# A change to a kernel

A Trainium2 kernel in Tile. Each change is traced through the code before it is run; then its result is given, and at the end why.

## The inputs

From the reference program:

~~~python
D_MODEL = 1024
BATCH = 1
SEQ = 512
DEPTH = 1
HEAD_DIM = 64
Q_BLOCK = 128
A_HEADS = 4
A_PATTERNS = ((128, 1), (512, 4), (2048, 16))
A_GROUPS = 3
A_WIDTH = A_HEADS * HEAD_DIM
B_HEADS = 4
B_WIDTH = B_HEADS * HEAD_DIM
IDX_HEADS = 4
IDX_DIM = 64
TOPK_MAX = 256
C_HEADS = 4
C_WIDTH = C_HEADS * HEAD_DIM
C_LORA_W = 32
C_LORA_A = 32
C_LORA_G = 64
C_LORA_V = 16
C_IN = 3 * C_WIDTH + C_LORA_W + C_LORA_A + C_LORA_G
C_GN_EPS = 64e-5
D_HEADS = 4
D_INNER = D_HEADS * HEAD_DIM
D_GROUPS = 2
D_STATE = 64
D_CONV = 4
D_CHUNK = 128
D_XBC = D_INNER + 2 * D_GROUPS * D_STATE
D_NORM_EPS = 1e-5
N_BRANCH = 4
BRANCH_WIDTH = 256
N_EXPERT_GROUPS = 4
EXPERTS_PER_GROUP = 8
N_EXPERTS = N_EXPERT_GROUPS * EXPERTS_PER_GROUP
TOP_K_EXPERTS = 2
D_EXPERT = 512
MOE_BLOCK = 128
LN_EPS = 1e-5
DEEPNORM_ALPHA = (2 * DEPTH) ** 0.25
DEEPNORM_BETA = (8 * DEPTH) ** -0.25
IN_WIDTH = sum(size for _, size in IN_SEGMENTS)
kernel_name = 'hybrid_gated_dilated_dsa_rwkv7_ssd_hiermoe'
~~~

The reference program's inputs, by name, type and shape:

~~~text
x: float32 [1, 512, 1024]
w_in: float32 [1, 1024, 9160]
c_mu: float32 [1, 896]
c_w0: float32 [1, 256]
c_w2: float32 [1, 32, 256]
c_a0: float32 [1, 256]
c_a2: float32 [1, 32, 256]
c_g2: float32 [1, 64, 256]
c_kk: float32 [1, 256]
c_ka: float32 [1, 256]
c_rk: float32 [1, 4, 64]
c_gn_w: float32 [1, 256]
c_gn_b: float32 [1, 256]
c_v0: float32 [0, 256]
c_v1: float32 [0, 256, 16]
c_v2: float32 [0, 16, 256]
d_conv_w: float32 [1, 4, 512]
d_conv_b: float32 [1, 512]
d_dt_bias: float32 [1, 4]
d_a_log: float32 [1, 4]
d_skip: float32 [1, 4]
d_norm_w: float32 [1, 256]
w_branch: float32 [1, 4, 256, 1024]
w_out: float32 [1, 1024, 1024]
ln1_g: float32 [1, 1024]
ln1_b: float32 [1, 1024]
r_group: float32 [1, 1024, 4]
r_group_b: float32 [1, 4]
r_expert: float32 [1, 1024, 32]
r_expert_b: float32 [1, 32]
e_gate: float32 [1, 32, 1024, 512]
e_up: float32 [1, 32, 1024, 512]
e_down: float32 [1, 32, 512, 1024]
ln2_g: float32 [1, 1024]
ln2_b: float32 [1, 1024]
~~~

## The kernel

This version passes the check below. Parts that the changes do not touch are left out, as marked.

~~~python
import math
from contextlib import ExitStack, nullcontext
import concourse.bass as bass
import concourse.tile as tile
from concourse import mybir
F32 = mybir.dt.float32
F32R = mybir.dt.float32r
BF16 = mybir.dt.bfloat16
I32 = mybir.dt.int32
U32 = mybir.dt.uint32
AF = mybir.ActivationFunctionType
OP = mybir.AluOpType
AX = mybir.AxisListType
PSUM = bass.MemoryType.PSUM
P = 128
T = 512
DM = 1024
# ... lines 18 to 30 left out
def setup_consts(K, tmp):
    nc, tc = K.nc, K.tc
    c = K.const
    K.zero = c.tile([P, 1], F32, name="zero")
# ... lines 35 to 39 left out
    K.eps = c.tile([P, 1], F32, name="eps")
    nc.gpsimd.memset(K.eps, LN_EPS)
    K.diff = K.wst.tile([P, P], F32, name="diff")
    nc.vector.tensor_copy(K.diff, it)
    K.ident = c.tile([P, P], F32, name="ident")
    nc.vector.tensor_scalar(K.ident, K.diff, 0.0, None, op0=OP.is_equal)
    K.tri = K.wst.tile([P, P], F32, name="tri")
    nc.vector.tensor_scalar(K.tri, K.diff, 0.0, None, op0=OP.is_ge)
def load_params(K, prm, tmp):
# ... lines 49 to 52 left out
    K.off = {}
    o = 0
    for i, (name, r) in enumerate(PARAM_ROWS):
        K.off[name] = o
# ... lines 57 to 60 left out
    nc.tensor.transpose(ps, raw, K.ident)
    K.col = tmp.tile([P, P], F32, name="pcol")
    nc.vector.tensor_copy(K.col, ps)
    K.half = tmp.tile([P, P], F32, name="phalf")
    nc.vector.tensor_scalar(K.half, ps, 0.5, None, op0=OP.mult)
# ... lines 66 to 68 left out
    K.pc = pc
    K.omu = tmp.tile([P, 7], F32, name="omu")
    nc.vector.tensor_scalar(K.omu, K.col[:, K.off["mu"]:K.off["mu"] + 7], -1.0, 1.0, op0=OP.mult, op1=OP.add)
    yield
def c_consts(K, sb):
    nc = K.nc
    V = nc.vector
    K.bd1 = sb.tile([P, P], F32, name="bd1")
# ... lines 77 to 79 left out
    K.bdm = sb.tile([P, P], F32, name="bdm")
    V.tensor_scalar(K.bdm, K.bd1, 1.0 / 64, None, op0=OP.mult)
    K.hs = sb.tile([P, 2], F32, name="hs")
    V.memset(K.hs, 0.0)
    V.memset(K.hs[0:64, 0:1], 1.0)
    V.memset(K.hs[64:128, 1:2], 1.0)
    K.mA = sb.tile([P, 2, P], F32, name="mA")
    V.tensor_scalar(K.mA[:, 0, :], K.diff, 0.0, None, op0=OP.is_gt)
    V.tensor_scalar(K.mA[:, 1, :], K.diff, 0.0, None, op0=OP.is_ge)
    V.tensor_tensor(K.mA, K.mA, K.bd1[:, None, :].to_broadcast([P, 2, P]), op=OP.mult)
    K.one = sb.tile([P, P], F32, name="one")
    V.memset(K.one, 1.0)
    K.rst = sb.tile([P, HT], F32, name="rst")
    nc.gpsimd.memset(K.rst, 1.0)
    nc.gpsimd.memset(K.rst.rearrange("p (c s) -> p c s", s=CCH)[:, :, 0:1], 0.0)
    with K.tc.tile_pool(name="ctmp", bufs=1, side="right", reuse_waits="tile") as tp:
# ... lines 96 to 107 left out
        K.lm = sb.tile([P, 2, P], F32, name="lm")
# ... lines 109 to 113 left out
        K.m16 = sb.tile([P, 8], F32, name="m16")
# ... lines 115 to 117 left out
    V = K.nc.vector
    i = pool.tile(list(x.shape), I32, name=name + "i")
    t = pool.tile(list(x.shape), F32, name=name + "t")
    V.tensor_scalar(i, x.bitcast(I32), 1, None, op0=OP.logical_shift_right)
# ... lines 122 to 125 left out
        V.tensor_tensor(t, y, y, op=OP.mult)
        V.tensor_tensor(t, t, x, op=OP.mult)
        V.scalar_tensor_tensor(y, t, 1.5, y, op0=OP.add, op1=OP.mult)
    return y
def head_scale(K, w, PB, nr):
    nc = K.nc
    nrb = w()
    nc.scalar.copy(nrb.rearrange("p (b h s) -> p (b h) s", h=2, s=64),
                   nr.rearrange("p b h -> p (b h)").unsqueeze(2).to_broadcast([P, 4, 64]))
    pn2 = PB()
    for b in range(2):
        nc.tensor.matmul(pn2[:, b * P:(b + 1) * P], nrb[:, b * P:(b + 1) * P], K.ident, start=True, stop=True)
    return pn2
def inverse16(K, AB, X, Y):
    nc = K.nc
    V, G = nc.vector, nc.gpsimd
    wk = K.cwk
    m = K.m16[:, :, None].to_broadcast([P, 8, 16])
# ... lines 144 to 158 left out
    for t in range(1, 16):
        tt = tmp.rearrange("p a b -> p (a b)")[:, 0:t * t].rearrange("p (j s) -> p j s", s=t)
        V.tensor_tensor(tt, xy[:, 0, 0:t, 0:t].rearrange("p s j -> p j s"),
                        bk[:, 0:t, t].unsqueeze(1).to_broadcast([32, t, t]), op=OP.mult)
# ... lines 163 to 169 left out
    for j, dst in enumerate((X, Y)):
        for u in range(4):
            G.tensor_tensor(dst[:, u, :].rearrange("p (b s) -> p b s", s=16),
                            xc[:, j, u].unsqueeze(1).to_broadcast([P, 8, 16]), m, op=OP.mult)
def branch_c(K, ct, hf, z, r, k, v, wl, state, emit):
    nc, tc = K.nc, K.tc
    V, G, A, TE = nc.vector, nc.gpsimd, nc.scalar, nc.tensor
# ... lines 177 to 182 left out
    PB = lambda: ps1.tile([P, HT], F32, name="c1")
# ... lines 184 to 189 left out
    A.activation(lw, pw, AF.Tanh, scale=0.5, bias=K.pc("w0", ct, half=True))
    V.tensor_scalar(lw, lw, C1, C1, op0=OP.mult, op1=OP.add)
# ... lines 192 to 194 left out
    A.activation(a, pa, AF.Tanh, scale=0.5, bias=K.pc("a0", ct, half=True))
    L = w()
    V.tensor_tensor_scan(L, K.rst, lw, 0.0, op0=OP.mult, op1=OP.add)
    lx = lw
    G.tensor_tensor(lx, L, lw, op=OP.subtract)
    A.activation(lx, lx, AF.Exp)
    pi = w()
    A.activation(pi, L, AF.Exp, scale=-1.0)
# ... lines 203 to 210 left out
    for b in range(2):
        TE.matmul(pn[:, b, :], sq[:, b * P:(b + 1) * P], K.hs, start=True, stop=True)
# ... lines 213 to 218 left out
    V.scalar_tensor_tensor(km, km, 1.0, k, op0=OP.add, op1=OP.mult)
# ... lines 220 to 222 left out
    TE.matmul(pbn, K.bd1, rkm, start=True, stop=True)
    bon = wk.tile([P, HT], F32, name="bon", bufs=2)
    V.tensor_tensor(bon, v, pbn, op=OP.mult)
# ... lines 226 to 231 left out
    V.scalar_tensor_tensor(bt, a, 1.0, kk, op0=OP.add, op1=OP.mult)
    G.tensor_tensor(bt, bt, pi, op=OP.mult)
    kt = km
    V.tensor_tensor(kt, km, pi, op=OP.mult)
    mA = K.mA.rearrange("p a t -> p (a t)")[:, None, :].to_broadcast([P, 2, 2 * P])
    AB, AK = [], []
    for src, dst, nm in ((bt, AB, "AB"), (kt, AK, "AK")):
# ... lines 239 to 241 left out
        end = prod(0, 0)
        for h, b in ((1, 0), (0, 1), (1, 1)):
            with tc.issue_after(end.ins):
                end = prod(h, b)
        for h in range(2):
            m_ = wk.tile([P, 2, 2, P], F32, name=f"{nm}{h}", bufs=K.cu_bufs)
            V.tensor_tensor(m_.rearrange("p b a t -> p b (a t)"), ps[h], mA, op=OP.mult)
            dst.append(m_)
    RW = wk.tile([P, 2, 2, 2, 64], F32, name="RW", bufs=K.cu_bufs)
    nat = wk.tile([P, 2, 3, P], F32, name="nat", bufs=K.cu_bufs)
    for b in range(2):
        bs_ = slice(b * P, b * P + P)
        pt = P4()
        for j, src in enumerate((ar[:, b, 0, :], bt[:, bs_], kt[:, bs_], v[:, bs_])):
            TE.transpose(pt[:, j, :], src, K.ident)
        A.copy(RW[:, b, :, 0, :], pt[:, 0, :].rearrange("p (h j) -> p h j", h=2))
        A.copy(nat[:, b], pt[:, 1:4, :])
    PB = lambda: ps2.tile([P, HT], F32, name="c2")
# ... lines 260 to 265 left out
    for lv in range(2):
        ps = P4()
        for u, (h, b) in enumerate(hb):
            TE.matmul(ps[:, u, :], AB[h][:, b, 0, :], X[:, u, :], start=True, stop=True)
        V.tensor_tensor(U, ps, K.lm[:, lv, None, :].to_broadcast([P, 4, P]), op=OP.mult)
# ... lines 271 to 275 left out
        pv = P4()
        for u in range(4):
            TE.matmul(pv[:, u, :], U[:, u, :], Y[:, u, :], start=True, stop=True)
        V.tensor_tensor(Y, Y, pv, op=OP.add)
# ... lines 280 to 285 left out
    for u, (h, b) in enumerate(hb):
# ... lines 287 to 354 left out
    pg = PB()
    TE.matmul(pg, wl[64:128, ct, :], z[64:128], start=True, stop=True)
    g = w()
    A.copy(g, pg)
# ... lines 359 to 361 left out
    TE.matmul(pm, K.bdm, y, start=True, stop=True)
    V.tensor_tensor(y, y, pm, op=OP.subtract)
# ... lines 364 to 366 left out
    for b in range(2):
        TE.matmul(pn[:, b, :], sq[:, b * P:(b + 1) * P], K.hs, start=True, stop=True)
# ... lines 369 to 371 left out
    V.tensor_tensor(y, y, pn2, op=OP.mult)
# ... lines 373 to 376 left out
def branch_d(K, xb, z, dt4, prm, emit):
    nc, tc = K.nc, K.tc
    V, G, A, TE = nc.vector, nc.gpsimd, nc.scalar, nc.tensor
    psb = K.psb
    with ExitStack() as st:
# ... lines 382 to 384 left out
        for i, n in enumerate(("dtb", "alog", "skip")):
            nc.scalar.dma_start(out=rows[:, i, :], in_=prm[n].rearrange("(o h) -> o h", o=1).to_broadcast([P, 4]))
# ... lines 387 to 389 left out
        V.tensor_tensor(v, dt4, rows[:, 0:1, :].to_broadcast([P, 4, 4]), op=OP.add)
# ... lines 391 to 394 left out
        V.tensor_scalar(u, e, 1.0, None, op0=OP.add)
# ... lines 396 to 399 left out
        V.tensor_scalar(mz, u, 0.0, None, op0=OP.is_equal)
        V.tensor_tensor(u, u, mz, op=OP.add)
        V.reciprocal(u, u)
        V.tensor_tensor(l, l, u, op=OP.mult)
        V.tensor_tensor(l, l, mz, op=OP.add)
        V.tensor_tensor(l, l, e, op=OP.mult)
        dt = sb.tile([P, 4, 4], F32, name="dt")
        V.scalar_tensor_tensor(dt, v, 0.0, l, op0=OP.max, op1=OP.add)
        da = sb.tile([P, 4, 4], F32, name="da")
        V.scalar_tensor_tensor(da, dt, -1.0, nea[:, None, :].to_broadcast([P, 4, 4]), op0=OP.mult, op1=OP.mult)
# ... lines 410 to 420 left out
        A.activation(yn, z, AF.Tanh, scale=0.5)
        V.scalar_tensor_tensor(z, yn, 1.0, z, op0=OP.add, op1=OP.mult)
# ... lines 423 to 427 left out
        for i, m in enumerate((K.tri, K.one)):
# ... lines 429 to 433 left out
        V.tensor_tensor(ecs[:, 1], pcc[:, 1], cc, op=OP.subtract)
# ... lines 435 to 437 left out
        for c in range(NB):
            cs = slice(c * P, c * P + P)
            pt = psb.tile([P, 3, P], F32, name="pb")
            for i in range(3):
                TE.transpose(pt[:, i, :], xc[:, i, cs], K.ident)
# ... lines 443 to 447 left out
            G.tensor_tensor(xd, hv(xs), dt[:, c, :].unsqueeze(2).to_broadcast([P, 4, 64]), op=OP.mult)
            pr = psb.tile([P, 4, P], F32, name="pb")
            for h in range(4):
                TE.matmul(pr[:, h, :], da[:, c, h:h + 1].to_broadcast([P, P]), K.tri, start=True, stop=True)
            cr = wk.tile([P, 4, P], F32, name="dcr", bufs=1)
            A.copy(cr, pr)
            dec = wk.tile([P, 4, P], F32, name="ddg")
            for h in range(4):
                V.tensor_scalar(dec[:, h, :], cr[:, h, :], cc[:, c, h:h + 1], 0.0, op0=OP.subtract, op1=OP.min)
            A.activation(dec, dec, AF.Exp)
            ec = ecs[:, :, c, :]
            pg = psb.tile([P, 4, P], F32, name="pb")
            pg1 = psb.tile([P, 4, P], F32, name="pb")
            for g, t_ in ((0, pg), (1, pg1)):
# ... lines 462 to 464 left out
            V.tensor_tensor(gm[:, 0], pg[:, 0], K.tri, op=OP.mult)
            V.tensor_tensor(gm[:, 1], pg1[:, 0], K.tri, op=OP.mult)
            for g in range(2):
                V.tensor_tensor(dec[:, 2 * g:2 * g + 2], dec[:, 2 * g:2 * g + 2],
                                gm[:, g:g + 1, :].to_broadcast([P, 2, P]), op=OP.mult)
# ... lines 470 to 473 left out
            G.tensor_tensor(y, hv(xs), rows[:, 2, :].unsqueeze(2).to_broadcast([P, 4, 64]), op=OP.mult)
            V.tensor_tensor(y, y, py, op=OP.add)
            if c > 0:
# ... lines 477 to 479 left out
                V.tensor_tensor(yo, po, ec[:, 0, :].unsqueeze(2).to_broadcast([P, 4, 64]), op=OP.mult)
                V.tensor_tensor(y, y, yo, op=OP.add)
            if c < NB - 1:
                G.tensor_tensor(xd, xd, ec[:, 1, :].unsqueeze(2).to_broadcast([P, 4, 64]), op=OP.mult)
# ... lines 484 to 500 left out
        V.tensor_tensor(yg, yg, ss.rearrange("p b g -> p (b g)").unsqueeze(2).to_broadcast([P, 8, P]), op=OP.mult)
        for ct in range(2):
            pt = psb.tile([P, T], F32, name="pb")
            for c in range(NB):
                TE.transpose(pt[:, c * P:c * P + P], yn[:, c, ct * P:ct * P + P], K.ident)
# ... lines 506 to 508 left out
def branch_b(K, st, q, k, v, iq, ik, iw, emit):
    nc, tc = K.nc, K.tc
    V, G, A, TE = nc.vector, nc.gpsimd, nc.scalar, nc.tensor
    psb = K.psb
    MARK, OUT = -3.4e38, -3.0e38
# ... lines 514 to 516 left out
    V.tensor_scalar(cau, K.diff, 0.0, OUT, op0=OP.is_gt, op1=OP.mult)
    cau2 = sb.tile([P, P], F32, name="cau2")
    V.tensor_scalar(cau2, K.diff, 0.0, NEG, op0=OP.is_gt, op1=OP.mult)
    bias = [cau2, None, None, None]
    for i in range(1, NB):
        n = P * (i + 1)
        qs = slice(i * P, i * P + P)
        acc = wk.tile([P, T], F32, name="acc", bufs=1)
        for h in range(4):
# ... lines 526 to 530 left out
            if h == 0:
                V.tensor_scalar(acc[:, :n], r[:, :n], iw[:, i, h:h + 1], 0.0, op0=OP.mult, op1=OP.add)
            else:
                V.scalar_tensor_tensor(acc[:, :n], r[:, :n], iw[:, i, h:h + 1], acc[:, :n],
                                       op0=OP.mult, op1=OP.add)
        G.tensor_tensor(acc[:, n - P:n], acc[:, n - P:n], cau, op=OP.add)
        w2 = wk.tile([P, T], F32, name="wk2", bufs=1)
        src, dst = acc, w2
# ... lines 539 to 547 left out
    for i in range(NB):
# ... lines 549 to 554 left out
        for h in range(4):
# ... lines 556 to 564 left out
            for j in range(i + 1):
                TE.transpose(pt[:, j * P:j * P + P], s[:, j * P:j * P + P], K.ident)
# ... lines 567 to 573 left out
        V.tensor_tensor(o, po, ls.unsqueeze(2).to_broadcast([P, 4, 64]), op=OP.mult)
        pt = psb.tile([P, 2, P], F32, name="pb")
        for ct in range(2):
            TE.transpose(pt[:, ct, :], o[:, 2 * ct:2 * ct + 2, :].rearrange("p h q -> p (h q)"), K.ident)
# ... lines 578 to 582 left out
    V = nc.vector
# ... lines 584 to 608 left out
def branch_a(K, st, q, k, v1, v2, v3, emit):
    nc, tc = K.nc, K.tc
    V, G, A, TE = nc.vector, nc.gpsimd, nc.scalar, nc.tensor
# ... lines 612 to 616 left out
    for i in range(NB):
# ... lines 618 to 629 left out
        for h in range(4):
# ... lines 631 to 647 left out
            for j in range(nj):
                TE.transpose(pt[:, j, :], s[:, j * P:j * P + P], K.ident)
            TE.transpose(pt[0:nk, 2, :], s[:, o2:o2 + nk], K.ident)
            TE.transpose(pt[0:nk, 3, :], s[:, o3:o3 + nk], K.ident)
# ... lines 652 to 662 left out
        V.reciprocal(ls, ls)
        o = wk.tile([P, 4, 64], F32, name="ao")
        V.tensor_tensor(o, po, ls.unsqueeze(2).to_broadcast([P, 4, 64]), op=OP.mult)
        pt = psb.tile([P, 2, P], F32, name="pb")
        for ct in range(2):
            TE.transpose(pt[:, ct, :], o[:, 2 * ct:2 * ct + 2, :].rearrange("p h q -> p (h q)"), K.ident)
            A.copy(oT[ct][:, i * P:i * P + P].rearrange("p (w r) -> p r w", r=4),
                   pt[:, ct, :].rearrange("p (r w) -> p r w", r=4))
    for ct in range(2):
        emit(ct, oT[ct])
NE = 32
DE = 512
CAP = 64
NS = 4
ND = NE - NS
TILES = (((14, 32), (15, 32), (16, 32), (17, 32)), ((2, 64), (3, 64)), ((4, 64), (5, 64)), ((0, 96), (27, 32)),
         ((6, 64), (7, 64)), ((8, 64), (9, 64)), ((18, 32), (19, 32), (20, 32), (21, 32)), ((1, 96), (26, 32)),
         ((10, 64), (11, 64)), ((22, 32), (23, 32), (24, 32), (25, 32)), ((12, 64), (13, 64)))
RESIDUAL = (2, 6)
NL = 8 + NE
FAR = 3e38
HALF = 2048
# ... lines 685 to 691 stand in the diff
    K.gb = K.wst.tile([P, 2, NL], F32, name="gbw")
    for j, n in enumerate(("lg", "lb")):
        ps = K.psb.tile([P, NL], F32, name="pb")
        for k in range(8):
            TE.matmul(ps, K.pc(n, k).to_broadcast([P, P]), wr[:, k, :], start=k == 0, stop=k == 7)
        if j:
            V.tensor_tensor(K.gb[:, 1], ps, rb, op=OP.add)
        else:
            V.tensor_copy(K.gb[:, 0], ps)
    o = K.off["lg"]
    V.tensor_tensor(wr, wr, K.col[:, o:o + 8].unsqueeze(2).to_broadcast([P, 8, NL]), op=OP.mult)
def router_product(K, x1, wr, b, k0, n, pl):
    TE = K.nc.tensor
    pt = K.psr.tile([P, n, P], F32, name="pr")
    for i in range(n):
        kt = k0 + i
        TE.transpose(pt[:, i, :], x1[:, b, kt * P:kt * P + P], K.ident)
    xt = K.rwk.tile([P, n, P], F32, name="rxt", bufs=2)
    K.nc.scalar.copy(xt, pt)
    def rest():
        for i in range(n):
            TE.matmul(pl, xt[:, i, :], wr[:, k0 + i, :], start=False, stop=k0 + i == 7, skip_group_check=True)
    return rest
def route_tiles(K, R):
    V, TE = K.nc.vector, K.nc.tensor
    keep = K.rsb
# ... lines 718 to 728 left out
    z = K.zero.to_broadcast([P, P])
# ... lines 730 to 733 left out
    R.pp = ps[:, 4 * NL:].rearrange("p (b n) -> p b n", n=NE)
def choose(K, R, b):
    nc = K.nc
    V, TE = nc.vector, nc.tensor
# ... lines 738 to 741 left out
        V.match_replace(out=out, in_to_replace=R.m8[:, i, b, :], in_values=vals, imm_value=-FAR)
# ... lines 743 to 746 left out
    V.scalar_tensor_tensor(e0.rearrange("p (g e) -> p g e", g=4), g[:, 0:4].unsqueeze(2).to_broadcast([P, 4, 8]), NEG,
# ... lines 748 to 754 left out
    for q in (b, NB)[:1 + (b == NB - 1)]:
        for c in range(b + 1):
            TE.matmul(R.pp[:, q, :], K.trib if c == q else K.oneb, R.ohs[:, c, :], start=False, stop=c == b,
                      skip_group_check=True)
    st = sb.tile([P, 2, NS], F32, name="rst", bufs=2)
    p_ = R.pp[:, b, 0:NS]
# ... lines 761 to 763 left out
    V.tensor_tensor(R.st[:, b, :, 0:NS], R.oh[:, :, b, 0:NS], st[:, 0:1].to_broadcast([P, 2, NS]), op=OP.mult)
    V.tensor_reduce(R.sl0[:, :, b], R.st[:, b], axis=AX.X, op=OP.add)
    yield
    V.tensor_copy(R.pos[:, b:b + 1 + (b == NB - 1), :], R.pp[:, b:b + 1 + (b == NB - 1), :])
    yield
def gates(K, R):
    V, A = K.nc.vector, K.nc.scalar
    sb = K.rwk
    s4 = lambda n: sb.tile([P, 4], F32, name=n)
    bc = lambda t, n: t.unsqueeze(2).to_broadcast([P, 4, n])
# ... lines 774 to 776 left out
    V.tensor_tensor(ge, gl, bc(gm, 4), op=OP.subtract)
    A.activation(ge, ge, AF.Exp)
    gs = s4("rgs")
    V.tensor_reduce(gs, ge, axis=AX.X, op=OP.add)
    e2 = s4("re2")
    V.tensor_tensor(e2, m2, m1, op=OP.subtract)
    A.activation(e2, e2, AF.Exp)
    den = s4("rden")
    V.scalar_tensor_tensor(den, e2, 1.0, gs, op0=OP.add, op1=OP.mult)
    R.g = [K.rsb.tile([P, 4], F32, name=f"rgt{j}") for j in range(2)]
    V.reciprocal(R.g[0], den)
    V.tensor_tensor(R.g[1], R.g[0], e2, op=OP.mult)
def at_place(K, R, sq, places=slice(0, ND)):
    K.nc.vector.tensor_tensor(sq, R.rank[:, None, :].to_broadcast(sq.shape),
                              K.plan[:, 0, places].unsqueeze(2).to_broadcast(sq.shape), op=OP.is_equal)
def load_order(K, R):
    V = K.nc.vector
    sb, keep = K.rwk, K.rsb
    ds_ = slice(NS, NE)
    key = sb.tile([P, ND], F32, name="rkey")
    V.scalar_tensor_tensor(key, R.pos[:, 4, ds_], float(NE), K.iof[:, ds_], op0=OP.mult, op1=OP.subtract)
# ... lines 798 to 800 left out
    for h in (slice(0, nh), slice(nh, ND)):
        V.tensor_tensor(sq, key[:, None, :].to_broadcast([P, nh, ND]), key[:, h].unsqueeze(2).to_broadcast([P, nh, ND]),
                        op=OP.is_gt)
        V.tensor_reduce(R.rank[:, h], sq, axis=AX.X, op=OP.add)
    for h in (slice(0, nh), slice(nh, ND)):
        at_place(K, R, sq, h)
        V.tensor_tensor(sq, sq, K.iof[:, None, ds_].to_broadcast([P, nh, ND]), op=OP.mult)
        V.tensor_reduce(key[:, h], sq, axis=AX.X, op=OP.add)
    R.order = keep.tile([P, ND], I32, name="rord")
    K.oend = V.tensor_copy(R.order, key).ins
def router(K, R):
    nc = K.nc
    V, G, A = nc.vector, nc.gpsimd, nc.scalar
    sb, keep = K.rwk, K.rsb
# ... lines 815 to 824 left out
    for o, h in ((key, slice(0, nh)), (k2, slice(nh, ND))):
        at_place(K, R, sq, h)
        V.tensor_tensor(sq, sq, K.plan[:, 1, h].unsqueeze(2).to_broadcast([P, nh, ND]), op=OP.mult)
        V.tensor_reduce(o, sq.rearrange("p q e -> p e q"), axis=AX.X, op=OP.add)
    V.tensor_tensor(key, key, k2, op=OP.add)
# ... lines 830 to 834 left out
    V.tensor_scalar(ki[1], ki[0], 8, None, op0=OP.logical_shift_right)
    V.tensor_scalar(ki[2], ki[0], 255, None, op0=OP.bitwise_and)
    V.tensor_copy(base[:, ds_], ki[1])
    V.tensor_copy(cap[:, ds_], ki[2])
    slots, left = sb.tile([P, 4, NE], F32, name="rslots"), sb.tile([P, 4, NE], F32, name="rleft")
    V.tensor_tensor(slots, pos[:, 0:4, :], base[:, None, :].to_broadcast([P, 4, NE]), op=OP.add)
    V.tensor_tensor(left, pos[:, 0:4, :], cap[:, None, :].to_broadcast([P, 4, NE]), op=OP.subtract)
    w3 = sb.tile([P, 4, NE], F32, name="rw3")
    R.slot, lf = [], []
    for j in range(2):
        sl = keep.tile([P, 4], F32, name=f"rsl{j}")
        l_, ov = s4(f"rlf{j}"), s4(f"rov{j}")
        V.tensor_tensor(w3, OH[j], left, op=OP.mult)
        V.tensor_reduce(l_, w3, axis=AX.X, op=OP.add)
        V.tensor_tensor(w3, OH[j], slots, op=OP.mult)
        V.tensor_reduce(sl, w3, axis=AX.X, op=OP.add)
        V.tensor_scalar(ov, l_, 0.0, 1e6, op0=OP.is_ge, op1=OP.mult)
        V.tensor_tensor(sl, sl, ov, op=OP.add)
        R.slot.append(sl)
        lf.append((l_, ov))
    nbk, over = row("rnbk"), row("rover")
    V.tensor_tensor(over, cnt, cap, op=OP.subtract)
    o8 = sb.tile([P, NE, 8], F32, name="ro8", tag="rsq", bufs=1, padded_shape=[P, ND * ND // 16, 8])
    V.tensor_tensor(o8, over.unsqueeze(2).to_broadcast([P, NE, 8]), K.thr[:, None, :].to_broadcast([P, NE, 8]),
                    op=OP.is_gt)
    V.tensor_reduce(nbk, o8, axis=AX.X, op=OP.add)
# ... lines 861 to 863 left out
    V.tensor_tensor_scan(R.bend, one, nbk, 0.0, op0=OP.mult, op1=OP.add)
    ob = row("rob")
    V.tensor_tensor(ob, R.bend, nbk, op=OP.subtract)
    R.oslot = []
    for j in range(2):
        l_, ov = lf[j]
        oj = keep.tile([P, 4], F32, name=f"ro{j}")
        V.tensor_tensor(w3, OH[j], ob[:, None, :].to_broadcast([P, 4, NE]), op=OP.mult)
        V.tensor_reduce(oj, w3, axis=AX.X, op=OP.add)
        V.scalar_tensor_tensor(oj, oj, float(P), l_, op0=OP.mult, op1=OP.add)
        V.scalar_tensor_tensor(oj, ov, -1e6, oj, op0=OP.add, op1=OP.add)
        R.oslot.append(oj)
def onehots(K, s, base, D, bs=range(NB)):
    V = K.nc.vector
    n = D.shape[2]
    sj = []
    for j in range(2):
        sj.append(s[j])
# ... lines 882 to 889 left out
def slot_gates(K, sj, g, c):
    V = K.nc.vector
# ... lines 892 to 894 left out
    for b in range(NB):
# ... lines 896 to 899 left out
        K.gend = V.tensor_tensor(G, G, t, op=OP.add).ins
        o.append(G)
    return o
class Gather:
    def __init__(self, K, xh, xl, D, pool=None):
        self.K, self.xh, self.xl, self.D = K, xh, xl, D
# ... lines 906 to 908 left out
        self.pool = pool or K.psm
    def part(self, h, b):
        TE, D, per = self.K.nc.tensor, self.D, self.per
# ... lines 912 to 920 left out
    def evac(self, h, xe):
        K = self.K
        for i in range(self.per):
# ... lines 924 to 927 left out
            else:
                self.end = K.nc.vector.tensor_scalar(xe[:, k, :], self.ps[h][:, i, :], g, b, op0=OP.mult, op1=OP.add)
# ... lines 930 to 934 left out
def expert_block(K, xe, gts, w, ex, out_acc, parts=((0, T), (T, DM)), done=None, spare=None, mid={}, fill=(),
                 first=False):
    nc, tc = K.nc, K.tc
    V, G, A, TE = nc.vector, nc.gpsimd, nc.scalar, nc.tensor
    psm, wk = K.psm, K.mwk
    pg = psm.tile([P, T], F32, name="pg", bufs=1)
    pu = psm.tile([P, T], F32, name="pu", bufs=1)
    for kind, ps in ((0, pg), (1, pu)):
        for kt in range(8):
            for e, c in ex:
                end = TE.matmul(ps[c, :], xe[:, kt, c], w(e, kind, kt, 0, T), start=kt == 0, stop=kt == 7,
                                skip_group_check=True)
            for f_ in mid.get((kind, kt), ()):
                with tc.issue_after(end.ins):
                    f_()
    h = wk.tile([P, T], F32, name="hh", tag="hh", bufs=1)
    K.send = A.activation(h, pg, AF.Silu).ins
    K.hend = V.tensor_tensor(h, h, pu, op=OP.mult).ins
    for f_ in fill[0:1]:
        f_(end.ins)
    pt = psm.tile([P, 4, P], F32, name="pm")
    for f in range(4):
        end = TE.transpose(pt[:, f, :], h[:, f::4], K.ident)
    hT = wk.tile([P, 4, P], F32, name="hT", tag="hh", bufs=1)
    A.copy(hT, pt)
    for f_ in fill[1:2]:
        f_(end.ins)
    pt = psm.tile([P, 4, P], F32, name="pm")
    for b, g in enumerate(gts):
        TE.transpose(pt[:, b, :], g, K.ident)
    DT = wk.tile([P, 4, P], F32R, name="DT", bufs=1)
    dg = wk.tile([P, 1], F32, name="dg", bufs=2)
    V.tensor_reduce(dg, pt, axis=AX.XY, op=OP.add)
    V.tensor_scalar(DT, pt, 0.0, None, op0=OP.not_equal)
    py = [psm.tile([P, T], F32, name="py", bufs=2) for _ in range(2)]
    at = lambda c0, c1: py[c0 // T][:, c0 % T:(c1 - 1) % T + 1]
# ... lines 971 to 974 left out
    def halves(c0, c1):
        if spare is not None:
            yh, yl = (spare[1][:, j * DM + c0:j * DM + c1] for j in range(2))
        else:
            yh, yl = (K.mwk2.tile([P, c1 - c0], F32R, name=n, tag=n, bufs=1, padded_shape=[P, T]) for n in ("yh", "yl"))
        K.yend = A.activation(yh, at(c0, c1), AF.Copy, scale=dg).ins
        V.scalar_tensor_tensor(yl, at(c0, c1), dg, yh.bitcast(F32), op0=OP.mult, op1=OP.subtract)
        return yh, yl
    def combine(i, c0, c1, yh, yl):
        for b in range(NB):
            ps = psm.tile([P, c1 - c0], F32, name="pm", padded_shape=[P, T])
            TE.matmul(ps, DT[:, b, :], yh, start=True, stop=False)
            end = TE.matmul(ps, DT[:, b, :], yl, start=False, stop=True)
# ... lines 988 to 990 left out
            elif spare is not None and (b, i) in POOLED:
                s = spare[0][:, POOLED.index((b, i)) % 8, 0:c1 - c0]
# ... lines 993 to 996 left out
            if done is not None:
                done(b, i)
        return end.ins
    if done is None:
# ... lines 1001 to 1004 left out
        return [lambda i=i, c=c: combine(i, *c, *ys[i]) for i, c in enumerate(parts)]
    ys = {}
    cend = end.ins
    for s in SEQ if spare is not None else ("p0", "c0", "p1", "c1"):
        i = int(s[1])
        c = parts[i]
        with tc.issue_after(cend) if s == "p1" else nullcontext():
# ... lines 1012 to 1017 left out
def split(K, hi, lo, src, eng):
# ... lines 1019 to 1023 left out
    nc.vector.tensor_tensor(lo, src, hi.bitcast(F32), op=OP.subtract)
def moe(K, xh, xl, out_acc, R, d0, residual, rest, load, load_rows, load_cols, small, last, ews):
    nc, tc = K.nc, K.tc
    V, G, A, TE = nc.vector, nc.gpsimd, nc.scalar, nc.tensor
# ... lines 1028 to 1030 left out
    tiles = [((2 * i, CAP), (2 * i + 1, CAP)) for i in range(NS // 2)] + list(TILES)
    nt = len(tiles)
    def strips(t):
        w_ = min(n_ for _, n_ in t)
        o = []
        for i, (_, n_) in enumerate(t):
            for _ in range(n_ // w_):
                o.append((i, slice(w_ * len(o), w_ * len(o) + w_)))
# ... lines 1039 to 1044 left out
    def rows(q, D, after):
        xe = K.mwk.tile([P, 8, min(2, nt - 2 * q) * P], F32, name="xe", tag="xe", bufs=1, padded_shape=[P, 8, 2 * P])
        if q:
            with tc.issue_after(after):
# ... lines 1049 to 1053 left out
    def slot(j, shape, dt, name):
        return ews[j].tile(shape, dt, name=name, tag=f"w{j}", padded_shape=[P, HALF // math.prod(shape[2:]), *shape[2:]])
    def overflow():
        sb = K.osb
        st = sb.tile([P, 8], F32, name="ost")
        for j in range(2):
            V.tensor_copy(st[:, 4 * j:4 * j + 4], R.oslot[j])
        vv = sb.tile([P, 2], F32, name="ovv")
        V.memset(vv, 0.0)
        ni = sb.tile([P, 1], I32, name="oni")
        V.tensor_copy(ni, R.bend[:, NE - 1:NE])
        n = nc.values_load(ni[0:1, 0:1], min_val=0, max_val=15, skip_runtime_bounds_check_because=why)
        with tc.For_i(0, n, 1):
            t = sb.tile([P, NE], F32, name="ot")
            ei = sb.tile([P, 2], F32, name="oei")
            V.tensor_scalar(t, R.bend, vv[:, 0:1], None, op0=OP.is_le)
            V.tensor_reduce(ei[:, 0:1], t, axis=AX.X, op=OP.add)
            ej = sb.tile([P, 1], I32, name="oej")
            V.tensor_scalar(ej, ei[:, 0:1], float(NE - 1), None, op0=OP.min)
            e = num(ej[0:1, 0:1])
            D = slot(6, [P, 4, P], F32R, "D1")
            sj = onehots(K, [st[:, 0:4], st[:, 4:8]], 0, D)
            xe = slot(7, [P, 8, P], F32, "xe1")
            Gather(K, xh, xl, D).all(xe)
            expert_block(K, xe, slot_gates(K, sj, R.g, 0), lambda e_, kind, k, c0, c1: small(kind, e, k, c0),
                         [(0, slice(0, P))], out_acc,
                         done=lambda b, i: None)
            V.tensor_scalar(vv[:, 0:1], vv[:, 0:1], 1.0, None, op0=OP.add)
            V.tensor_scalar(st, st, -float(P), None, op0=OP.add)
            for b in range(NB):
                for i in range(len(LAST)):
                    done(b, i)
    quad = [spots(0)]
    xe = rows(0, None, None)
    prev = []
    n = o = 0
    for pr, tl in enumerate(tiles):
        end = pr == nt - 1
        ne = len(tl)
        if pr < NS // 2:
            es = [e for e, _ in tl]
        else:
            es = [num(R.order[0:1, o + i:o + i + 1]) for i in range(ne)]
            o += ne
        wt = {}
        for kind in range(2 if end else 3):
            for q in range(2):
                for i in range(ne):
                    wt[i, kind, q] = load(n, kind, es[i], q) if not (end and kind and q) else None
                    n += 1
        if end:
            for r in range(2):
                for i in range(2):
                    wt[i, 1, 1] = load_rows(n - 2 + i, 1, es[i], 1, r, wt[i, 1, 1])
            for c0, c1 in LAST:
# ... lines 1109 to 1115 stand in the diff
            if end:
                return wt[e, 2, c0 // T][:, k * T + c0 % T:k * T + (c1 - 1) % T + 1]
            return wt[e, 2, k // 2][:, k % 2 * DM + c0:k % 2 * DM + c1]
        sj = quad[pr // 2][1]
        h = pr % 2
        cs = slice(h * P, h * P + P)
        gts = []
        def early(after):
            if pr == 0:
                with tc.issue_after(d0[1].end.ins):
                    load_order(K, R)
                with tc.issue_after(K.oend):
                    gates(K, R)
            gts.extend(slot_gates(K, sj, R.g, h * P))
            if end:
                with tc.issue_after(K.send):
                    root()
        def late(after):
            nonlocal xe
            if pr == 0:
                with tc.issue_after(K.hend):
                    rest()
            elif not end:
                with tc.issue_after(after):
                    prev[1]()
# ... lines 1141 to 1150 stand in the diff
def moe_consts(K, tmp):
    nc, c = K.nc, K.const
    i2 = tmp.tile([P, 256], I32, name="i2")
    nc.gpsimd.iota(i2, pattern=[[1, 256]], base=0, channel_multiplier=0)
    K.iof = c.tile([P, 256], F32, name="iof")
    nc.vector.tensor_copy(K.iof, i2)
    K.thr = c.tile([P, 8], F32, name="thr")
    nc.vector.tensor_scalar(K.thr, K.iof[:, 0:8], float(P), None, op0=OP.mult)
    K.sbase = c.tile([P, NS], F32, name="sbase")
    nc.vector.tensor_scalar(K.sbase, K.iof[:, 0:NS], float(CAP), 1.0, op0=OP.mult, op1=OP.add)
    K.trib = c.tile([P, P], BF16, name="trib")
    nc.vector.tensor_scalar(K.trib, K.diff, 0.0, None, op0=OP.is_gt)
    K.oneb = c.tile([P, P], BF16, name="oneb")
    nc.vector.memset(K.oneb, 1.0)
    K.one1 = c.tile([P, 1], F32, name="one1")
    nc.vector.memset(K.one1, 1.0)
def moe_plan(K):
    nc = K.nc
    K.plan = K.rsb.tile([P, 2, ND], F32, name="plan")
    pi = K.rsb.tile([P, 2, ND], I32, name="plani")
    flat = [x for t in TILES for x in t]
    first = [CAP * NS + P * i + sum(n for _, n in t[:j]) for i, t in enumerate(TILES) for j in range(len(t))]
    for i, vals in enumerate(([r for r, _ in flat], [256 * f + n for f, (_, n) in zip(first, flat)])):
# ... lines 1174 to 1184 left out
class Proj:
    def __init__(self, K, w_in, xh, xl):
        self.K, self.w, self.xh, self.xl = K, w_in, xh, xl
# ... lines 1188 to 1191 left out
    def piece(self, rows, cols):
        K = self.K
        n = sum(c for _, c in cols)
        tl = lambda p, name, dt, bufs, w=260: p.tile([P, 2, n], dt, name=name, tag=name, bufs=bufs, padded_shape=[P, 2, w])
        raw = tl(K.rawp, "wraw", F32, K.raw_bufs)
# ... lines 1197 to 1200 left out
        hi, lo = (tl(K.wst, name, F32R, K.hi_bufs, K.hi_cols) for name in ("whi", "wlo"))
        split(K, hi, lo, raw, "a")
        return hi, lo
    def chans(self, cols, evac, before=lambda: None):
        K = self.K
        TE = K.nc.tensor
        n = sum(c for _, c in cols) // P
        ps = [K.psa.tile([P, T], F32, name="mm", tag="mm") for _ in range(n)]
        for kq, (hi, lo) in enumerate(self.pieces(cols)):
            for i in range(n):
                cs = slice(i * P, i * P + P)
                for k in range(2):
# ... lines 1213 to 1215 left out
                    end = TE.matmul(ps[i], lo[:, k, cs], self.xh[:, kk, :], start=False, stop=kk == 7)
        self.end = end.ins
# ... lines 1218 to 1220 left out
    def toks(self, cols, sel, evac):
        K = self.K
        TE = K.nc.tensor
        n = sum(c for _, c in cols)
        pcs = list(self.pieces(cols))
        for b in range(NB):
            ps = K.psa.tile([P, T], F32, name="mm", tag="mm")
            s = sel(b)
            for kq, (hi, lo) in enumerate(pcs):
# ... lines 1230 to 1235 left out
def out_product(K, pj, first, pool, xh, xl, evac, mid):
    TE = K.nc.tensor
    def one(ps, b, kk, k, hi, lo, start, stop):
# ... lines 1239 to 1241 left out
        pj.end = TE.matmul(ps, xl[:, kk, s], hi[:, k, :], start=False, stop=stop and kk == 7,
                           skip_group_check=True).ins
    for c in range(2):
        ps = [K.psa.tile([P, 2, 256], F32, name="mm", tag="mm") for _ in range(2)]
        for kq, (hi, lo) in enumerate(pj.pieces([(c * 256, 256)]) if c else first):
# ... lines 1247 to 1252 left out
    K.wst, K.hi_bufs, K.hi_cols = pool, 4, 256
    pcs.append(list(pj.pieces([(768, 256)])))
    for b in range(NB):
        for c, pc in zip((2, 3), pcs):
            ps = K.psa.tile([P, 256], F32, name="mm", tag="mm", padded_shape=[P, T])
            for kq, (hi, lo) in enumerate(pc):
                for k in range(2):
                    one(ps, b, 2 * kq + k, k, hi, lo, True, True)
                if kq == 1 and b > 1:
                    mid()
            evac(c, b, ps)
def row_bcast(eng, dst, src):
    eng.dma_start(out=dst, in_=src.rearrange("(o h) -> o h", o=1).to_broadcast(dst.shape))
class Norm:
    def __init__(self, K, x, parts):
        self.K, self.x, self.parts = K, x, parts
        self.st, self.rs = {}, {}
    def stats(self, b, i):
        K, (c0, c1) = self.K, self.parts[i]
        if b not in self.st:
            self.st[b] = K.lnw.tile([P, len(self.parts), 6], F32, name="lnst", bufs=4, padded_shape=[P, 4, 6])
        K.nc.vector.bn_stats(out=self.st[b][:, i, :], in_=self.x[:, b, c0:c1])
    def coef(self, b, shift=True):
        K = self.K
        V, A = K.nc.vector, K.nc.scalar
        rs = self.rs[b] = K.lnw.tile([P, 4], F32, name="lnrs", bufs=4)
        V.bn_aggr(out=rs[:, 2:4], in_=self.st[b])
        A.activation(rs[:, 0:1], rs[:, 3:4], AF.Sqrt, bias=K.eps)
# ... lines 1281 to 1284 left out
def layer_kernel(tc, a, out):
    nc = tc.nc
    V, G, A, TE = nc.vector, nc.gpsimd, nc.scalar, nc.tensor
# ... lines 1288 to 1297 left out
    with top:
# ... lines 1299 to 1313 left out
        for b in range(NB):
            x0 = x0p.tile([P, DM], F32, name="x0", bufs=4)
            nc.sync.dma_start(out=x0, in_=xv[:, b, :])
            for h in range(2):
                pt = (K.psa.tile([P, 4, P], F32, name="mm", tag="mm") if h else
                      K.psb.tile([P, 4, P], F32, name="pb"))
                for i in range(4):
                    kt = 4 * h + i
                    TE.transpose(pt[:, i, :], x0[:, kt * P:kt * P + P], K.ident)
                ks, ts = slice(4 * h, 4 * h + 4), slice(b * P, b * P + P)
                end = A.copy(xh[:, ks, ts], pt)
                V.tensor_tensor(xl[:, ks, ts], pt, xh[:, ks, ts].bitcast(F32), op=OP.subtract)
        prm = load_params(K, {"mu": a["c_mu"][0], "w0": a["c_w0"][0], "a0": a["c_a0"][0], "kk": a["c_kk"][0],
# ... lines 1327 to 1329 left out
                        "lg": a["ln1_g"][0], "lb": a["ln1_b"][0]}, K.wst)
# ... lines 1331 to 1350 left out
        with tc.issue_after(end.ins):
# ... lines 1352 to 1417 left out
        def fetch(st, p_, names):
            o = []
            for n in names:
                t_ = p_.tile(list(sd[n].shape), F32, name="i" + n)
                nc.scalar.dma_start(out=t_, in_=sd[n])
                o.append(t_)
# ... lines 1424 to 1427 left out
        ai = pool(ast, "ai")
        aq = fetch(ast, ai, [f"aq{g}" for g in range(3)])
        ak = fetch(ast, ai, [f"ak{g}" for g in range(3)])
        av = fetch(ast, ai, [f"av{g}" for g in range(3)])
        branch_a(K, ast, [[t_[:, c].rearrange("p (b r w) -> p b r w", r=4, w=32) for c in range(2)] for t_ in aq],
                 [[t_[:, c].rearrange("p (r j) -> p r j", r=4) if g else t_[:, c] for c in range(2)]
                  for g, t_ in enumerate(ak)], av[0], av[1], av[2], put(0))
        bst.close()
        ast.close()
        K.msb = pool(top, "msb", "right")
        K.lnw = pool(top, "lnw", "right", bufs=2)
        K.rsb = pool(top, "rsb", "right")
        x1 = acc = K.msb.tile([P, 4, DM], F32, name="acc")
        nc.scalar.dma_start(out=x1, in_=xv)
        R = Ctx()
        wr = K.wst.tile([P, 8, NL], F32, name="wr")
        V.memset(wr[:, :, 4:8], 0.0)
        nc.gpsimd.dma_start(out=wr[:, :, 0:4], in_=a["r_group"][0].rearrange("(k p) c -> p k c", p=P))
        nc.gpsimd.dma_start(out=wr[:, :, 8:NL], in_=a["r_expert"][0].rearrange("(k p) c -> p k c", p=P))
        rb = K.wst.tile([P, NL], F32, name="rb")
        V.memset(rb[:, 4:8], -FAR)
        row_bcast(nc.gpsimd, rb[:, 0:4], a["r_group_b"][0])
# ... lines 1450 to 1458 stand in the diff
        wsrc = (a["e_gate"][0], a["e_up"][0], a["e_down"][0])
        def wview(kind, e):
            src = wsrc[kind][e:e + 1] if isinstance(e, int) else wsrc[kind][bass.ds(e, 1)]
            return src.rearrange("e (p k) f -> p (e k f)", p=P)
        early = {}
        def half(n):
            j = n % len(ews)
            return ews[j].tile([P, HALF], F32, name=f"w{j}", tag=f"w{j}")
        def load_early(m, after):
            n, q = m // 2, m % 2
            if not q:
                early[n] = half(n)
            cq = slice(q * 1024, q * 1024 + 1024)
            V.tensor_copy(early[n][:, cq][:, 0:1], after)
            h0 = n // 2 % 2 * HALF
            nc.sync.dma_start(out=early[n][:, cq], in_=wview(n // 4, n % 2)[:, h0 + q * 1024:h0 + q * 1024 + 1024])
        mT = gp.tile([P, 8, T], F32, name="mT")
        for it, n in enumerate((3, 2, 1, 0)):
            oh = gp.tile([P, 2, T], F32R, name="oh")
            ol = gp.tile([P, 2, T], F32R, name="ol")
            for k in range(2):
# ... lines 1480 to 1482 left out
                V.scalar_tensor_tensor(ol[:, k, :], oT, 0.5, oh[:, k, :].bitcast(F32), op0=OP.mult, op1=OP.subtract)
            for jp in range(4):
# ... lines 1485 to 1506 left out
                pj.chans([(OFF_G + n * DM + jp * 256, 256)], ev)
# ... lines 1508 to 1528 left out
        def load_cols(n, e, c0, c1, t_):
            t_ = half(n) if t_ is None else t_
            cut = lambda ap, c: ap.rearrange("p (f c) -> p f c", f=4)[:, :, c:c + c1 - c0]
            K.lend = nc.sync.dma_start(out=cut(t_, c0 % T), in_=cut(wview(2, e), c0)).ins
            return t_
        def small(kind, e, k, c0):
            t_ = ews[5].tile([P, T], F32, name="wsm", tag="w5", padded_shape=[P, HALF])
            o = k * (T, T, DM)[kind] + c0
# ... lines 1537 to 1546 left out
        n1 = Norm(K, x1, [(c, c + 256) for c in range(0, DM, 256)])
        ga = Gather(K, xh, xl, D, psq)
        def ev(c, b, ps):
# ... lines 1550 to 1556 left out
            todo.append(lambda: logits(c, b))
        def logits(c, b):
            fin = router_product(K, x1, wr, b, 2 * c, 2, R.pl[:, b])
            todo.append(lambda: sums(c, b, fin))
        def sums(c, b, fin):
# ... lines 1562 to 1565 left out
            V.scalar_tensor_tensor(lg, K.gb[:, 0], rs[:, 1:2], K.gb[:, 1], op0=OP.mult, op1=OP.add)
# ... lines 1567 to 1571 left out
        def wait(n, f):
            todo.append(f if not n else lambda: wait(n - 1, f))
        def normed(b):
            rs = n1.rs[b]
            for h in range(2):
# ... lines 1577 to 1581 left out
                G.tensor_tensor(xl[:, :, js], xb, xh[:, :, js].bitcast(F32), op=OP.subtract)
# ... lines 1583 to 1589 left out
        def run():
            n = len(todo)
            with tc.issue_after(wo.end):
                for f in todo[:n]:
                    f()
            del todo[:n]
        todo, late = [], []
        parts = [(h, b) for b in range(NB) for h in range(4)]
        out_product(K, wo, first, wst2, xh, xl, ev, run)
        run()
        for n in (2, 6):
            early_parts(n)
            run()
        early_parts(len(parts))
        lst.close()
        wst2st.close()
        wst.close()
        ew2 = [pool(top, f"ew2{i}", "right") for i in range(6)]
        ews += [ew2[i] for i in (2, 3, 5, 0, 1, 4)]
        K.mwk = pool(top, "mwk", bufs=2)
        rst = ExitStack()
        K.rwk = pool(rst, "rw2")
        ps1.close()
        K.psm = pool(top, "psm", bufs=4, space=PSUM)
        K.osb = K.rsb
        def residual(i):
            gb = [K.psm.tile([P, T], F32, name="pm") for _ in range(2)]
# ... lines 1617 to 1623 stand in the diff
                    cs = slice(i * T + q * 256, i * T + q * 256 + 256)
                    g_, b_ = (t_[:, q * 256:q * 256 + 256] for t_ in gb)
                    t = K.mwk2.tile([P, 256], F32, name="rt", bufs=1)
                    js = slice(b * P + 64 * i + 32 * q, b * P + 64 * i + 32 * q + 32)
                    part = lambda x: x[:, :, js].bitcast(F32).rearrange("p k j -> p j k")
                    V.tensor_tensor(t.rearrange("p (j k) -> p j k", k=8), part(xh), part(xl), op=OP.add)
                    V.scalar_tensor_tensor(t, t, ALPHA, g_, op0=OP.mult, op1=OP.mult)
                    V.tensor_tensor(t, t, acc[:, b, cs], op=OP.add)
                    V.scalar_tensor_tensor(acc[:, b, cs], b_, ALPHA, t, op0=OP.mult, op1=OP.add)
        def rest():
            router(K, R)
            rst.close()
            K.mwk2 = pool(top, "mwk2")
# ... lines 1637 to 1647 stand in the diff
            outs = {}
            def done(b, i):
                n2.stats(b, i)
                if i < len(LAST) - 1:
                    return
                rs = n2.coef(b, False)
                dev, mean = rs[:, 0:1], rs[:, 2:3]
# ... lines 1655 to 1661 stand in the diff
                    else:
# ... lines 1663 to 1673 stand in the diff
        'r_group', 'r_group_b', 'r_expert', 'r_expert_b', 'e_gate', 'e_up', 'e_down', 'ln2_g', 'ln2_b']
def kernel(**inputs):
    import numpy as np
    import concourse.bacc as bacc
    from concourse.bass_utils import run_bass_kernel_spmd
    nc = bacc.Bacc("TRN2", target_bir_lowering=False, num_devices=1)
    arrays, args = {}, {}
    for n in _INS:
        v = np.ascontiguousarray(inputs[n])
        arrays["in_" + n] = v
        args[n] = nc.dram_tensor("in_" + n, v.shape, mybir.dt.from_np(v.dtype), kind="ExternalInput").ap()
    out = nc.dram_tensor("out_0", (1, T, DM), F32, kind="ExternalOutput").ap()
    with tile.TileContext(nc) as tc:
        layer_kernel(tc, args, out)
    r = run_bass_kernel_spmd(nc, [arrays], core_ids=[0])
    return r.results[0]["out_0"]
~~~

## The check

Each version is built for the chip and then run in the instruction-level simulator with its race detector on. The run must end, and the outputs must be finite and agree with the reference within bounds. A version can fail by a data race, a semaphore race, a deadlock, NaN or inf, wrong values, a read of memory that it has not written, or a refusal by the build. The simulator fills memory that was never written with NaN and refuses most reads of bytes that still belong to an earlier tile. Tile gives a tile its slot at its first write; tiles of one tag take their slots in the order in which the code first writes them, while other ready work may be reordered; a deadlock over slots is found when the kernel is built.

## Change 1, to the kernel above

~~~diff
--- before.py
+++ after.py
@@ -685,7 +685,7 @@
 LAST = tuple((c, c + 256) for c in range(0, 1024, 256))
 SEQ = ("p0", "c0", "p1", "p2", "c1", "p3", "c2", "c3")
 POOLED = [(b, i) for i in range(3) for b in (1, 3)]
-APPLY = ("pp", "pv", "pv", "vv")
+APPLY = ("pp", "pp", "pp", "vv")
 OUT = [(1, 0), (2, 0), (0, 0), (3, 0), (1, 1), (3, 1), (0, 1), (2, 1)]
 def router_weights(K, wr, rb):
     V, TE = K.nc.vector, K.nc.tensor
@@ -1109,7 +1109,7 @@
                 for i in range(2):
                     q = c0 // T
                     wt[i, 2, q] = load_cols(n + 2 * q + i, es[i], c0, c1, wt.get((i, 2, q)))
-            done, root, spare = last(n + 4, K.lend)
+            done, root, gain, spare = last(n + 4, K.lend)
         def w(e, kind, k, c0, c1):
             if kind < 2:
                 return wt[e, kind, k // 4][:, k % 4 * T:k % 4 * T + T]
@@ -1141,10 +1141,13 @@
             if pr in RESIDUAL:
                 with tc.issue_after(after):
                     residual(RESIDUAL.index(pr))
+            if end:
+                with tc.issue_after(after):
+                    gain()
             if h and not end:
                 quad.append(spots(pr // 2 + 1))
                 xe = rows(pr // 2 + 1, quad[-1][0], after)
-        mid = {(0, 7): prev[:1], (1, 3): prev[1:] if end else []} if pr else {}
+        mid = ({(0, 3): prev[:1], (0, 7): prev[1:]} if end else {(0, 7): prev[:1]}) if pr else {}
         prev = expert_block(K, xe[:, :, cs], gts, w, strips(tl), out_acc,
                             **(dict(parts=LAST, done=done, spare=spare) if end else {}), mid=mid, fill=(early, late), first=pr == 0)
     overflow()
@@ -1450,9 +1453,10 @@
         row_bcast(nc.gpsimd, rb[:, 8:NL], a["r_expert_b"][0])
         moe_plan(K)
         K.ln1c = K.rsb.tile([P, 2, 8], F32, name="ln1c")
-        K.gb8 = K.rsb.tile([8, T // 2], F32, name="gb8")
+        K.gb8 = K.rsb.tile([12, T // 2], F32, name="gb8")
+        for i, n in enumerate(("ln1_g", "ln1_b", "ln2_g")):
+            nc.gpsimd.dma_start(out=K.gb8[4 * i:4 * i + 4, :], in_=a[n][0].rearrange("(r c) -> r c", r=4))
         for i, n in enumerate(("ln1_g", "ln1_b")):
-            nc.gpsimd.dma_start(out=K.gb8[4 * i:4 * i + 4, :], in_=a[n][0].rearrange("(r c) -> r c", r=4))
             nc.gpsimd.dma_start(out=K.ln1c[:, i, :], in_=a[n][0].rearrange("(p k) -> p k", p=P))
         ew1 = pool(top, "ew1", "right")
         ews = [ew1] * 10
@@ -1617,7 +1621,7 @@
             for j in range(2):
                 for q in range(2):
                     r = 4 * j + 2 * i + q
-                    TE.matmul(gb[j][:, 256 * q:256 * q + 256], K.ident[0:8, r:r + 1].to_broadcast([8, P]), K.gb8,
+                    TE.matmul(gb[j][:, 256 * q:256 * q + 256], K.ident[0:12, r:r + 1].to_broadcast([12, P]), K.gb8,
                               start=True, stop=True)
             for b in range(NB):
                 for q in range(2):
@@ -1637,11 +1641,17 @@
         ov = out[0].rearrange("(b p) c -> p b c", p=P)
         def last(n, after):
             tl = lambda m: ews[m % len(ews)].tile([P, 2, DM], F32, name="yo", tag=f"w{m % len(ews)}")
-            gb = tl(n)
+            b2 = tl(n)[:, 0, :]
             with tc.issue_after(after):
-                row_bcast(nc.sync, gb[:, 0, :], a["ln2_g"][0])
-                row_bcast(nc.sync, gb[:, 1, :], a["ln2_b"][0])
-            g2, b2 = gb[:, 0, :], gb[:, 1, :]
+                row_bcast(nc.sync, b2, a["ln2_b"][0])
+            g2 = []
+            def gain():
+                for h, tag in enumerate(("pg", "pu")):
+                    g2.append(K.psm.tile([P, T], F32, name=tag, bufs=1))
+                    for q in range(2):
+                        r = 8 + 2 * h + q
+                        TE.matmul(g2[h][:, 256 * q:256 * q + 256], K.ident[0:12, r:r + 1].to_broadcast([12, P]), K.gb8,
+                                  start=True, stop=True)
             ys = [tl(n + 1), tl(n + 2)]
             n2 = Norm(K, acc, LAST)
             root = K.lnw.tile([P, 1], F32, name="lnw0", bufs=1)
@@ -1655,7 +1665,7 @@
                 for h in range(2):
                     hs = slice(h * T, h * T + T)
                     y = ys[b // 2][:, b % 2, hs]
-                    V.scalar_tensor_tensor(y, acc[:, b, hs], mean, g2[:, hs], op0=OP.subtract, op1=OP.mult)
+                    V.scalar_tensor_tensor(y, acc[:, b, hs], mean, g2[h], op0=OP.subtract, op1=OP.mult)
                     if APPLY[b][h] == "p":
                         A.mul(y, y, dev)
                         G.tensor_tensor(y, y, b2[:, hs], op=OP.add)
@@ -1663,11 +1673,11 @@
                         V.scalar_tensor_tensor(y, y, dev, b2[:, hs], op0=OP.mult, op1=OP.add)
                     outs[b, h] = y
                 if b == NB - 1:
-                    for b, h in OUT:
-                        nc.sync.dma_start(out=ov[:, b, h * T:h * T + T], in_=outs[b, h])
+                    for i, (b, h) in enumerate(OUT):
+                        (nc.sync, nc.scalar)[i % 2].dma_start(out=ov[:, b, h * T:h * T + T], in_=outs[b, h])
             spare = tl(n + 3).rearrange("p a (b c) -> p (a b) c", c=256)
             j = (n + 4) % len(ews)
-            return done, lambda: A.activation(root, K.eps, AF.Sqrt), (spare, ews[j].tile([P, 2 * DM], F32R, name="ye", tag=f"w{j}"))
+            return done, lambda: A.activation(root, K.eps, AF.Sqrt), gain, (spare, ews[j].tile([P, 2 * DM], F32R, name="ye", tag=f"w{j}"))
         moe(K, xh, xl, acc, R, (sl0, ga), residual, rest, load, load_rows, load_cols, small, last, ews)
 _INS = ['x', 'w_in', 'c_mu', 'c_w0', 'c_w2', 'c_a0', 'c_a2', 'c_g2', 'c_kk', 'c_ka', 'c_rk', 'c_gn_w', 'c_gn_b',
         'd_conv_w', 'd_conv_b', 'd_dt_bias', 'd_a_log', 'd_skip', 'd_norm_w', 'w_branch', 'w_out', 'ln1_g', 'ln1_b',
~~~

### Trace

1. The hunks in order.
- `APPLY`: rows 1 and 2 go from "pv" to "pp", so their half 1 takes the ScalarE plus GpSimd path on SBUF tiles `y` and `b2`.
- `done, root, gain, spare = last(...)`: a fourth value is unpacked.
- `late`: on the last tile it calls `gain()` under `issue_after(after)`.
- `mid`: on the last tile the previous combines move to (0,3) and (0,7).
- `K.gb8`: 8 to 12 rows of 256, with three DMAs of 4 rows.
- `residual`: the contraction goes from 8 to 12 partitions.
- `last`: `b2` is half of one "yo" tile. `g2` becomes two PSUM tiles with names "pg" and "pu", `bufs=1`, filled by four matmuls.
- `done`: reads `g2[h]` instead of SBUF `g2[:, hs]`.
- The output DMAs alternate `nc.sync` and `nc.scalar`.
- The return has four values.

2. `gb8`: are all 12 rows written, with the right content? i = 0, 1, 2 writes rows 0:4, 4:8 and 8:12, each from 1024 values viewed as "(r c) -> r c" with r=4, so 256 columns. In `residual`, r = 4j + 2i + q runs 0..7. The lhsT `K.ident[0:12, r:r+1]` broadcast to [12, 128] selects row r, and the added rows contribute finite gains times 0. No NaN row exists. In `gain`, r = 8 + 2h + q gives 8, 9, 10, 11: h=0 gets columns 0..511 and h=1 gets 512..1023. The values are right, and rhs and lhsT both start at partition 0.

3. `mid`: does `prev` have the needed entries? Tile 11 runs `expert_block` with default `parts` of two halves and `done=None`, so it returns two lambdas. `prev[:1]` goes at (0,3) and `prev[1:]` at (0,7), each once, because `late` calls `prev[1]()` only in `elif not end`. Both run before the last tile's own combines. This closes.

4. Is `g2` filled in trace order before `done` indexes it? `fill[1:2]` runs `late` after `A.copy(hT, pt)`; the combines, which call `done(b, i)`, come later in `expert_block`. By then `g2` has two entries. The list is filled at trace time, so no index error arises.

5. Slots of "pg" and "pu" on the last tile. `expert_block` takes `pg = psm.tile([P, T], F32, name="pg", bufs=1)` and likewise `pu`. The last reads of these are `A.activation(h, pg, AF.Silu)` and `V.tensor_tensor(h, h, pu, ...)`, both traced before `gain`. Untagged tiles here share by name, as with `name="pm"` in `residual` and in `expert_block`, so `g2` lives in those same two banks; with pg 1, pu 1, py 2 and pm 4 the eight banks are used up. The first `gain` matmul waits for Silu and the multiply, neither of which needs `g2`. No cycle arises inside the last tile.

6. Operand rules in `done`: `V.scalar_tensor_tensor(y, acc[:, b, hs], mean, g2[h], ...)` has `acc` in SBUF and `g2[h]` in PSUM. The Trainium skill's PSUM page allows VectorE at most one PSUM tensor input, and this is one. The GpSimd add touches only `y` and `b2`, both SBUF. `A.mul(y, y, dev)` is SBUF as well. Legal.

7. Who else takes "pg" and "pu" after `gain`? After the tile loop, `moe` calls `overflow()`. Its body calls `expert_block(K, xe, slot_gates(...), lambda ..., [(0, slice(0, P))], out_acc, done=lambda b, i: None)`. That block again does `psm.tile(... name="pg", bufs=1)` and `"pu"`, and its first matmuls write them. So a third generation of each tag asks for the one slot held by `g2[0]` and `g2[1]`.

8. Is `g2` finished by then? After that block, `overflow` runs `for b in range(NB): for i in range(len(LAST)): done(b, i)`. `done` there is the `moe` variable unpacked from `last(n + 4, K.lend)`, the same closure over `g2`. For i = 3, the last part, it passes the early return and reads `g2[0]` and `g2[1]` for each b. So `g2` has eight readers traced after the overflow block's first write to "pg" and "pu". The release of each `g2` tile depends on all accessors, those eight included.

9. Did the earlier arrangement collide the same way? The old `gb` was an SBUF "yo" tile. Counting loads: 30 experts at 6 plus 2 at 4 give n = 188; `last` receives 192, and with `len(ews)` 16 the tags are w0 for gb, w1 and w2 for `ys`, w3 for `spare`, w4 for "ye". `overflow` uses slot 6, slot 7 and `ews[5]`, so w5, w6 and w7. No shared slot existed there; the PSUM `g2` removes that separation.

10. Does the order of the two close into a cycle? The overflow `pg` write waits for the release of `g2[0]`. That release waits for `done`'s `scalar_tensor_tensor` inside the loop. That instruction reads `acc`, which the overflow block's `combine` updates from "pm" products of `DT` and `yh`/`yl`; these come from `py`, from `hT`, from `h`, which reads `pg` through Silu. So `pg` waits on a read that depends on `pg`. The same holds for `pu`. Only one slot per tag exists, so no reordering helps.

11. Could the loop's running zero trips avoid it? `n` is a runtime value, so `For_i` traces the body once in any case and slots are assigned for it at build. The trip count does not enter.

12. Output DMAs: each `outs[b, h]` is read after its producers through tile tracking, and the eight destinations are disjoint blocks of `out`. SP and ACT both issue HWDGE copies, with no transpose. Nothing to add.

13. Weighing: gain rows, contraction size, operand legality and `mid` hold. One fault remains, certain on every schedule: `g2` sits in the single "pg"/"pu" slots while `overflow` needs those slots before it re-reads `g2` through `done`. The forecast is a slot deadlock found when the kernel is built, before any simulated instruction.

Verdict before the run: it deadlocks (chance of passing: 4 in 100).

### Result

The version deadlocked.

~~~text
DeadlockException: Deadlock detected!
Tile wsm_11213 (needed by I-11214, InstDMACopy from kernel.py::1541) is waiting for a slot of tag 'w5' of pool 'ew1' (bufs=1); all of that tag's slots are held by wsm_11210.
Tile pg_11208 (needed by I-11212, InstMatmult from kernel.py::945) is waiting for a slot of tag 'pg' (without tag= or offset=, a tile's tag is its name) of pool 'psm' (bufs=1); all of that tag's slots are held by pg_10876.
If the tiles on a line above must be live at the same time, raise bufs= for their tag or give some of them another tag.
  line 1696, in kernel: with tile.TileContext(nc) as tc:
~~~

## Trying a fix

Step 10 found this cycle. `pg_11208`, wanted by matmul I-11212, waits for `pg_10876`, which is `g2[0]`; `wsm_11213` waits for `wsm_11210`, likely held for that stalled matmul. A repair that keeps the gain in "pg" and "pu" can give the loop's `done` calls a gain written after the block's use of those two.

~~~diff
--- before.py
+++ after.py
@@ -1081,4 +1081,5 @@
             V.tensor_scalar(vv[:, 0:1], vv[:, 0:1], 1.0, None, op0=OP.add)
             V.tensor_scalar(st, st, -float(P), None, op0=OP.add)
+            gain()
             for b in range(NB):
                 for i in range(len(LAST)):
@@ -1647,4 +1648,5 @@
             g2 = []
             def gain():
+                g2.clear()
                 for h, tag in enumerate(("pg", "pu")):
                     g2.append(K.psm.tile([P, T], F32, name=tag, bufs=1))
~~~

The first `g2` pair now has its last reader before the loop, so the block can take both banks. Inside the loop the second pair follows the Silu and the multiply, and `done` reads that pair. `K.gb8` and `K.ident` are unchanged, and no bank is added. The remaining risk is a fault hidden by the failed build, such as the alternating output queues or the moved combines; a pass is still much likelier. Chance of passing: 87 in 100.

The patched version passed the check.

The run confirms that the build now finishes and the outputs pass; it was not made on a chip. It does not test `gain()` or `g2.clear()` alone, nor show whether the overflow loop made any trip. The patch cures the fault and keeps the gain in PSUM, at the price of four more matmuls on each overflow trip. The "likely" about `wsm_11210` rests on left-out lines.

## Why change 1 failed

The deciding rule comes from the message (a tile without a tag shares by name; `bufs=1` is one slot) together with the order of the code and the dependence of `done` on the block through `acc`. Before the change the gain lay in an SBUF "yo" tile tagged w0, which the overflow block does not use.

On a chip. The build stops while the instructions are being ordered, so no program exists and nothing reaches a chip.

The trace in hindsight. Steps 7, 8 and 10 decided it. Step 8 is false in one count: "The release of each `g2` tile depends on all accessors, those eight included". Each tile has four readers in the loop, one per b for its h; eight is the total for both. The recount in step 9 holds: 30 × 6 + 8 = 188, `last` gets 192, 192 % 16 = 0, so w0 to w4 against w5 to w7. Step 10's chain from `py` to `acc` passes through left-out lines of `expert_block`, so that the `done` reads in the loop must follow the block's combines is inferred, not printed. The trace did not foresee the "w5" line, which is gone in the patched version although no line of `small` was patched, so it was a consequence. The failing version ran no instruction; the patched version passed with the lines of steps 2, 6 and 12 in it, though none of them was tested alone.

To carry over. When a value moves from its own tile into a `bufs=1` tag that another block also takes, list every later reader of the value, here the `done` calls in `overflow()`, and check that none of them has to come after the first write of a newer tile of that tag.
